# A change to a kernel

A Trainium2 kernel in Tile. Each change is traced through the code before it is run; then its result is given, and at the end why.

## The inputs

From the reference program:

~~~python
D_MODEL = 1024
BATCH = 1
SEQ = 1024
DEPTH = 2
CHUNK = 64
N_EVEN = (DEPTH + 1) // 2
N_ODD = DEPTH // 2
EPS = 1e-6
S5_WIDTH = D_MODEL
S5_GROUP = 16
S5_GROUPS = S5_WIDTH // S5_GROUP
S5_STATE = 64
RET_HEADS = 8
RET_DK = D_MODEL // (2 * RET_HEADS)
RET_DV = D_MODEL // RET_HEADS
RET_QK = RET_HEADS * RET_DK
RET_WIDTH = RET_HEADS * RET_DV
ROPE_BASE = 10000.0
AB_IN = 2 * S5_WIDTH + 2 * RET_QK + 2 * RET_WIDTH
AB_MIX = S5_WIDTH + RET_WIDTH
CONV_WIDTH = D_MODEL
CONV_K = 31
C_IN = 3 * CONV_WIDTH
kernel_name = 'hybrid_s5_retention_conformer_conv'
_drawn_inputs = setup_inputs
def setup_inputs(seed: int = 0) -> dict:
    key = jax.random.key(seed)
    ks = jax.random.split(key, 24)
    f32 = jnp.float32
    nrm = lambda k, shape, s: jax.random.normal(k, shape, f32) * s
    G, N, H = S5_GROUPS, S5_STATE, S5_GROUP
    a_re = -0.5 + nrm(ks[4], (N_EVEN, G, N), 0.01)
    a_im = math.pi * jnp.arange(N, dtype=f32)[None, None, :] + nrm(ks[5], (N_EVEN, G, N), 0.01)
    log_dt = jax.random.uniform(ks[6], (N_EVEN, G), f32, math.log(1e-3), math.log(1e-1))
    return {
        'x': nrm(ks[0], (BATCH, SEQ, D_MODEL), 1.0),
        'norm_g': 1.0 + nrm(ks[1], (DEPTH, D_MODEL), 0.01),
        'final_g': 1.0 + nrm(ks[2], (D_MODEL,), 0.01),
        'w_in_ab': nrm(ks[3], (N_EVEN, D_MODEL, AB_IN), D_MODEL ** -0.5),
        's5_a_re': a_re,
        's5_a_im': a_im,
        's5_log_dt': log_dt,
        's5_b_re': nrm(ks[7], (N_EVEN, G, N, H), (2.0 * H) ** -0.5),
        's5_b_im': nrm(ks[8], (N_EVEN, G, N, H), (2.0 * H) ** -0.5),
        's5_c_re': nrm(ks[9], (N_EVEN, G, H, N), (2.0 * N) ** -0.5),
        's5_c_im': nrm(ks[10], (N_EVEN, G, H, N), (2.0 * N) ** -0.5),
        's5_d': nrm(ks[11], (N_EVEN, S5_WIDTH), 1.0),
        's5_glu_w': nrm(ks[12], (N_EVEN, S5_WIDTH, S5_WIDTH), S5_WIDTH ** -0.5),
        's5_glu_b': nrm(ks[13], (N_EVEN, S5_WIDTH), 0.01),
        'w_out_ab': nrm(ks[14], (N_EVEN, AB_MIX, D_MODEL), AB_MIX ** -0.5),
        'w_in_c': nrm(ks[15], (N_ODD, D_MODEL, C_IN), D_MODEL ** -0.5),
        'conv_w': nrm(ks[16], (N_ODD, CONV_K, CONV_WIDTH), CONV_K ** -0.5),
        'conv_b': nrm(ks[17], (N_ODD, CONV_WIDTH), 0.01),
        'conv_ln_g': 1.0 + nrm(ks[18], (N_ODD, CONV_WIDTH), 0.01),
        'conv_ln_b': nrm(ks[19], (N_ODD, CONV_WIDTH), 0.01),
        'w_out_c': nrm(ks[20], (N_ODD, CONV_WIDTH, D_MODEL), CONV_WIDTH ** -0.5),
    }
def setup_inputs(seed=0):
    import zlib
    import numpy as np
    out = dict(_drawn_inputs(seed))
    spreads = {}
    factors = {'norm_g': 5.542,
     'final_g': 30.85,
     's5_a_re': 64.0,
     's5_a_im': 50.504,
     's5_log_dt': 51.168,
     's5_b_re': 64.0,
     's5_b_im': 64.0,
     's5_c_re': 64.0,
     's5_c_im': 64.0,
     's5_glu_b': 8.0,
     'conv_b': 8.0,
     'conv_ln_g': 49.534,
     'conv_ln_b': 47.93}
    for name, (base, spread) in spreads.items():
        noise = np.random.default_rng([zlib.crc32(name.encode()), seed]).standard_normal(out[name].shape)
        drawn = base * np.exp(spread * noise) if base else spread * noise
        out[name] = __import__('jax').numpy.asarray(drawn.astype(out[name].dtype))
    for name, factor in factors.items():
        out[name] = (out[name] * factor).astype(out[name].dtype)
    return out
~~~

## The kernel

This version passes the check below. Parts that the changes do not touch are left out, as marked.

~~~python
import math
from contextlib import ExitStack, nullcontext, contextmanager
from itertools import chain, islice
import numpy as np
import concourse.bass as bass
import concourse.tile as tile
from concourse import mybir
from concourse.masks import make_identity
F32 = mybir.dt.float32
F32R = mybir.dt.float32r
I32 = mybir.dt.int32
AF = mybir.ActivationFunctionType
# ... lines 13 to 15 left out
P = 128
D = 1024
T = 1024
KB = 8
HALF = 512
# ... lines 21 to 31 left out
TP = 6
# ... lines 33 to 39 left out
class Halves:
    def __init__(self, tiles):
        self.tiles = [t[:].rearrange("p (k n) -> p k n", k=KB // 2) for t in tiles]
    def __getitem__(self, i):
        p, kb, n = i
        return self.tiles[kb // (KB // 2)][p, kb % (KB // 2), n]
class Trunk:
# ... lines 47 to 50 left out
    def pool(self, name, bufs=1, space=None, stack=None, side=None):
# ... lines 52 to 60 left out
    def vec(self, which, kb):
        return self.vecs[:, which * KB + kb: which * KB + kb + 1]
# ... lines 63 to 95 left out
    def wload(self, src, name):
# ... lines 97 to 100 left out
        key, twice = name[:-2], name[:2] in TWICE and name[:-2] + "_1" in self.wnames
        if twice and key in self.lo_d:
            return self.wload_again(src, name, self.lo_d[key])
        tiles = None
# ... lines 105 to 111 left out
    def wload_again(self, src, name, low):
        nc = self.nc
        wf = self.wp.tile([P, D], F32, name=f"wf_{name}", tag="wf", bufs=3)
        wh = self.wp.tile([P, KB, P], F32R, name=f"wh_{name}", tag="wh", bufs=3)
        fl = "p k n -> p (k n)"
        nc.sync.dma_start(wf[:], src.rearrange(fl))
        nc.scalar.copy(wh[:].rearrange(fl), wf[:])
        if name in ("woc3_1", "woc4_1"):
            tiles = [self.op_tile(self.opA, "A1", f"wl{i}_{name}") for i in range(2)]
# ... lines 121 to 123 left out
        wl = self.wp.tile([P, KB, P], F32R, name=f"wl_{name}", tag="wl", bufs=3)
# ... lines 125 to 127 left out
    def wload_f32(self, src, name):
        wf = self.wp.tile([P, D], F32, name=f"wf_{name}", tag="wf", bufs=3)
        self.nc.sync.dma_start(wf[:], src if len(src.shape) == 2 else src.rearrange("p k n -> p (k n)"))
        return wf
    def wload_split(self, wf, name, e):
        wh = self.wp.tile([P, KB, P], F32R, name=f"wh_{name}", tag="wh", bufs=3)
        wl = self.wp.tile([P, KB, P], F32R, name=f"wl_{name}", tag="wl", bufs=3)
        fl = "p k n -> p (k n)"
        self.nc.scalar.copy(wh[:].rearrange(fl), wf[:])
        e.tensor_tensor(wl[:].rearrange(fl), wf[:], wh[:].rearrange(fl).bitcast(F32), op=ALU.subtract)
        return wh, wl
    def wload_sums(self, name):
        i, nb = int(name[1]), int(name[3])
# ... lines 141 to 183 left out
    def weight_low(self, pool, k, tags, bufs, e=None):
        nm, nb, h = ("cb", "ca")[k % 2], k // 4, k // 2 % 2
# ... lines 186 to 196 left out
        nb, c = k // 2, slice(k % 2 * HALF, (k % 2 + 1) * HALF)
# ... lines 198 to 211 left out
    def wload_pieces(self, src, name, pieces, lo):
        nc = self.nc
        wf = self.wp.tile([P, D], F32, name=f"wf_{name}", tag="wf", bufs=3)
        wh = self.wp.tile([P, KB, P], F32R, name=f"wh_{name}", tag="wh", bufs=3)
        wl = self.wp.tile([P, KB, P], F32R, name=f"wl_{name}", tag="wl", bufs=3)
        yield wh, wl
        fl = "p k n -> p (k n)"
        for i in range(pieces):
            c = slice(i * D // pieces, (i + 1) * D // pieces)
            nc.sync.dma_start(wf[:, c], src.rearrange(fl)[:, c])
            h = wh[:].rearrange(fl)[:, c]
            nc.scalar.copy(h, wf[:, c])
            lo[i].tensor_tensor(wl[:].rearrange(fl)[:, c], wf[:, c], h.bitcast(F32), op=ALU.subtract)
# ... lines 225 to 227 left out
        wh, wl = w
# ... lines 229 to 232 left out
    def gemm(self, ps, w, xs, hold=None):
        seq = [(w, xs, kb) for kb in range(KB)]
        self.gemm_seq(ps, seq, hold)
    def gemm_seq(self, ps, seq, hold=None):
# ... lines 237 to 241 left out
    def op_tile(self, pool, tag, name):
        return pool.tile([P, HALF], F32R, name=name, tag=tag)
    def run(self):
        tc, nc, A = self.tc, self.nc, self.A
        self.ps_mm = self.pool("ps_mm", 3, PSUM)
        self.cp = self.pool("cp")
        self.wp = self.pool("wp")
        self.opA = self.pool("opA", 16)
# ... lines 250 to 267 left out
        self.yr_d = dt("yr_d", [D, T])
# ... lines 269 to 279 left out
    def layer0_front(self, st):
# ... lines 281 to 285 left out
        xs = [[None] * KB for _ in range(2)]
        self.plan()
        ssum = ev.tile([P, T], F32, name="ssum")
        self.vecs = self.cp.tile([P, 7 * KB], F32, name="vecs")
        xt = {}
        def squares(kb):
# ... lines 292 to 297 left out
            for h in range(2):
                c = slice(h * HALF, (h + 1) * HALF)
                nc.vector.tensor_tensor(ssum[:, c] if kb == KB - 1 else acc[h][:], acc[h][:], sq[:, c], op=ALU.add)
# ... lines 301 to 304 left out
        for kb in range(KB):
# ... lines 306 to 313 left out
            for h in range(2):
# ... lines 315 to 322 left out
                xh = self.op_tile(self.opA, f"A{h}", f"xh_{kb}_{h}")
                xl = self.op_tile(self.opA, f"A{h}", f"xl_{kb}_{h}")
                nc.scalar.mul(xh[:], t[:, c], g)
                xl_ins = nc.vector.scalar_tensor_tensor(xl[:], t[:, c], g, xh[:].bitcast(F32),
                                                        op0=ALU.mult, op1=ALU.subtract)
                xs[h][kb] = (xh, xl)
            if kb == KB - 2:
                split = xl_ins
        with self.tc.issue_after(split.ins):
            for kb in range(KB):
                squares(kb)
        self.xs = xs
        w2 = [self.wnext(f"u{nb}", ahead=1) for nb in range(2)]
        u01 = [[self.bank(f"mm_u{nb}_{h}", aux=nb == 1 or h == 1) for h in range(2)] for nb in range(2)]
        for kb in range(KB):
            for nb in range(2):
                for h in range(2):
                    self.mm3(u01[nb][h][:], w2[nb], kb, (xs[h][kb][0][:], xs[h][kb][1][:]), kb == 0, kb == KB - 1)
# ... lines 341 to 384 left out
        for nb in range(3):
# ... lines 386 to 397 left out
        for nb in range(5, 8):
# ... lines 399 to 404 left out
        for nb in range(8, 24):
# ... lines 406 to 431 left out
    def square_sum(self, pool, t, nb, h, key, accs):
        nc = self.nc
        tag = "sacc" if nb == 0 else "cs" if (key, nb, h) == ("s1", KB - 1, 0) else "ev"
# ... lines 435 to 438 left out
        elif nb < KB - 1:
# ... lines 440 to 468 left out
    def spread(self, ps, r4, pool, name, tag="dg", bufs=1):
        nb = r4.shape[1]
# ... lines 471 to 477 left out
        nb = n // P
        bank = (lambda nm: banks.tile([P, HALF], F32, name=nm, tag="cn")) if banks else self.bank
        ps = bank(f"{name}_ps")
# ... lines 481 to 492 left out
    def s5_params(self, sp, tp):
# ... lines 494 to 497 left out
        def t(shape=(NP,), dt=F32, keep=None):
# ... lines 499 to 501 left out
            return tp.tile([P, *shape], dt, name=f"s5t{n_[0]}", tag=f"s5t_{'x'.join(map(str, shape))}_{dt}",
# ... lines 503 to 516 left out
        are, aim, ldt = prm[:, 0, :], prm[:, 1, :], prm[:, 2, :]
        br, bi = load("s5_br", (NP, 16), tp), load("s5_bi", (NP, 16), tp)
# ... lines 519 to 545 left out
        live = t()
# ... lines 547 to 662 left out
        x2 = [tp.tile([P, 2, NP, 16], F32, name=f"s5bb{i}", tag="sq", bufs=2) for i in range(2)]
# ... lines 664 to 673 left out
    def outer(self, B, o_r, o_i, ar, ai, br, bi, view, op_r=ALU.subtract, op_i=ALU.add):
# ... lines 675 to 773 left out
        ps = [self.bank(f"y{g2}_{B}") for g2 in range(2)]
# ... lines 775 to 886 left out
    def ret_values(self, vp):
# ... lines 888 to 908 left out
        spare = [tuple(vp.tile([P, HALF], F32R, name=f"xt{q}{kb}") for q in "hl") for kb in range(4)]
        xs = {1: self.xs[0][:4], 2: self.xs[0][4:], 3: self.xs[1][4:], 6: fetch(2, x12), 7: fetch(3, spare)}
# ... lines 911 to 939 left out
    def ret_heads(self, pair, K, Q, qadds, V, turned):
# ... lines 941 to 943 left out
        for hf in range(2):
# ... lines 945 to 949 left out
            self.last_kt = v.tensor_tensor(kt[:, 4 * hf:4 * hf + 4, :], ps[:].rearrange("p (b d) -> p b d", b=4),
                                           kd.unsqueeze(1).broadcast_to([P, 4, P]), op=ALU.mult)
        with self.tc.issue_after(self.last_kt.ins):
# ... lines 953 to 989 left out
        if pair == 2:
            self.masked_2 = self.masked[1]
        gts = []
        for hh in range(2):
            h = 2 * pair + hh
            gt = rp.tile([P, T], F32, name=f"grl_{h}", tag="grl", bufs=3)
            with self.tc.issue_after(self.masked[0].ins):
                nc.sync.dma_start(gt[:], self.gr_d[h * P:(h + 1) * P])
            gts.append(gt)
        todo = []
        for hf in range(2):
            pss = [self.bank(f"ro{hf}_{2 * pair + hh}") for hh in range(2)]
            def products():
                for b4 in range(4):
                    b = 4 * hf + b4
                    for hh in range(2):
                        r = slice(64 * hh, 64 * hh + 64)
                        if b:
                            yield nc.tensor.matmul(pss[hh][:, b4 * P:(b4 + 1) * P], Q[r, b * P:(b + 1) * P],
                                                   S[r, b, :], start=b4 == (hf == 0), stop=False)
                for hh in range(2):
                    for b4 in range(4):
                        b = 4 * hf + b4
                        yield nc.tensor.matmul(pss[hh][:, b4 * P:(b4 + 1) * P], sc[hh][:, b, :],
                                               V(pair, b, hh), start=False, stop=b4 == 3)
            last_ro = self.chained(products())
            ons = []
            for hh in range(2):
                h, ps = 2 * pair + hh, pss[hh]
                st6 = rp.tile([P, 4, 6], F32, name=f"st_{h}_{hf}", tag="bst", bufs=2)
                mv = rp.tile([P, 4, 2], F32, name=f"mv_{h}_{hf}", tag="bmv", bufs=2)
                for b4 in range(4):
                    v.bn_stats(st6[:, b4, :], ps[:, b4 * P:(b4 + 1) * P])
                    v.bn_aggr(mv[:, b4, :], st6[:, b4, :])
                rs = rp.tile([P, 4], F32, name=f"rs_{h}_{hf}", tag="brs", bufs=2)
                self.last_rs = self.rsqrt(rs[:], mv[:, :, 1], eps=self.reps[:, h:h + 1])
                on = rp.tile([P, 4, P], F32, name=f"on_{h}_{hf}", tag="on", bufs=3)
                for b4 in range(4):
                    v.tensor_scalar(on[:, b4, :], ps[:, b4 * P:(b4 + 1) * P], mv[:, b4, 0:1],
                                                   rs[:, b4:b4 + 1], op0=ALU.subtract, op1=ALU.mult)
                ons.append(on)
            todo.append(ons)
            for hb in ((), (0, 1))[hf]:
                for hh in (1, 0):
                    tp = self.bank(f"rt{hb}_{2 * pair + hh}")
                    last_ro = self.chained((nc.tensor.transpose(tp[:, b4 * P:(b4 + 1) * P], todo[hb][hh][:, b4, :],
                                                                self.ident[:]) for b4 in (3, 2, 1, 0)), last_ro)
                    c = slice(hb * HALF, (hb + 1) * HALF)
                    v.tensor_tensor(gts[hh][:, c], tp[:], gts[hh][:, c], op=ALU.mult)
        for hh in range(2):
            h = 2 * pair + hh
            nc.sync.dma_start(self.yr_d[h * P:(h + 1) * P], gts[hh][:])
    def split(self, src, hi, lo, eng, behind=None):
        self.nc.scalar.copy(hi[:], src)
        with self.tc.issue_after(behind.ins) if behind else nullcontext():
            eng.tensor_tensor(lo[:], src, hi[:].bitcast(F32), op=ALU.subtract)
    def layer0_back_and_layer1(self, st):
        nc, A = self.nc, self.A
        v, gp = nc.vector, nc.gpsimd
        lp = self.lp
        opB = self.pool("opB", 16, stack=st)
        self.ps_aux = self.pool("ps_aux1", 1, PSUM, stack=st)
        ps_cv = self.pool("ps_cv", 2, PSUM, stack=st)
        hs = lambda h: slice(h * HALF, (h + 1) * HALF)
        rows = lambda k: slice(k * P, (k + 1) * P)
        def quarter(name, srcs, h, tag, behind=None, e=v):
            res = []
            for kb, src in enumerate(srcs):
                if tag == "wf":
                    if kb % 2 == 0:
                        f2 = self.wp.tile([P, 2, HALF], F32, name=f"{name}f{kb}", tag="wf", bufs=3)
                    f = f2[:, kb % 2, :]
                else:
                    f = lp.tile([P, HALF], F32, name=f"{name}f{kb}", tag="tp", bufs=TP)[:]
                nc.sync.dma_start(f, src)
                a, b = (self.op_tile(self.opA, f"A{h}", f"{name}{q}{kb}") for q in "hl")
                self.split(f, a, b, e, behind)
                res.append((a, b))
            return res
        def y_quarter(k, h, *at):
            return quarter(f"y{k + 1}{h + 1}", [self.yn_d[rows(4 * k + kb), hs(h)] for kb in range(4)], *at)
        def t_quarter(i, *at):
# ... lines 1072 to 1078 stand in the diff
            for k in islice(left, n):
                self.weight_low(lp, k, (("u", "u"), ("u", "u")), 5, gp)
        SIDE, FREE = ("cs", "pilot", "cq", "sq"), ("xs", "xs", "sacc", "dg")
        def kept_tile(name, tag):
            return lp.tile([P, HALF], F32, name=name, tag=tag, bufs=2 if tag == "xs" else 1)
        def part(i, b, w, ps, start=False, stop=False):
            wh, wl = (t[:].rearrange("p (a k) n -> p a k n", a=2)[:, b % 2] for t in w)
            for k, (xh, xl) in enumerate(yq[i]):
                for m, (l, r) in enumerate(((wh, xh), (wh, xl), (wl, xh))):
                    self.last_mm = nc.tensor.matmul(ps, l[:, k, :], r[:], start=start and k == m == 0,
                                                    stop=stop and k == 3 and m == 2, skip_group_check=True)
        def gated(nb, h, src, sg):
            yg = lp.tile([P, HALF], F32, name=f"yg{nb}_{h}", tag="ld", bufs=2)
            nc.sync.dma_start(yg[:], self.gs_d[rows(nb), hs(h)])
            yn = lp.tile([P, HALF], F32, name=f"yn{nb}_{h}", tag="ev", bufs=3)
            nc.sync.dma_start(yn[:], self.yn_d[rows(nb), hs(h)])
            gp.tensor_tensor(yg[:], yg[:], yn[:], op=ALU.mult)
            nc.scalar.activation(sg[:], src, AF.Tanh, scale=0.5, bias=hgb[:, nb:nb + 1])
            end = v.scalar_tensor_tensor(sg[:], sg[:], 1.0, yg[:], op0=ALU.add, op1=ALU.mult)
            if h == 0:
                a, b = (self.op_tile(opB, "B0", f"ys{q}{nb}") for q in "hl")
                nc.scalar.mul(a[:], sg[:], 0.5)
                end = v.scalar_tensor_tensor(b[:], sg[:], 0.5, a[:].bitcast(F32), op0=ALU.mult, op1=ALU.subtract)
                ys0[nb], sg0[nb] = (a, b), sg
                return end
            yr1 = lp.tile([P, HALF], F32, name=f"yr1_{nb}", tag="tp", bufs=TP)
            nc.sync.dma_start(yr1[:], self.yr_d[rows(nb), hs(1)])
# ... lines 1106 to 1111 stand in the diff
            ps = {b: self.bank(f"mm_glu1_{b}", aux=False) for b in bs}
            w = self.wnext(f"G1_{j}")
            for b in bs:
                part(1, b, w, ps[b][:], start=True)
                m1[b] = kept_tile(f"gm1_{b}", SIDE[b])
                nc.scalar.copy(m1[b][:], ps[b][:])
            w = self.wnext(f"G2_{j}")
            for b in bs:
                part(2, b, w, ps[b][:], stop=True)
                gated(b, 0, ps[b][:], lp.tile([P, HALF], F32, name=f"sg{b}_0", tag="u", bufs=5))
        yq[6] = t_quarter(2, 1, "tp", self.last_kt, gp)
        yq[7] = t_quarter(3, 1, "tp", self.masked[0])
        ps = [self.bank(f"mm_glu6_{b}", aux=b == 3) for b in range(4)]
        for i in (6, 7, 4):
            if i == 7:
                yq[4] = t_quarter(4, 0, "tp")
                yq[5] = t_quarter(1, 0, "tp", None, gp)
            if i == 4:
                yq[3] = y_quarter(1, 1, 1, "tp", None, gp)
            for j in range(2):
                w = self.wnext(f"G{i}_{j}")
                for b in (2 * j, 2 * j + 1):
                    part(i, b, w, ps[b][:], start=i == 6, stop=i == 4)
                    if i == 6:
                        v.tensor_tensor(ps[b][:], ps[b][:], m1[b][:], op=ALU.add)
                        u2[b] = kept_tile(f"gu2_{b}", FREE[b])
                        nc.scalar.copy(u2[b][:], ps[b][:])
                    elif i == 7:
                        u3[b] = kept_tile(f"gu3_{b}", SIDE[b])
                        nc.scalar.copy(u3[b][:], ps[b][:])
                    else:
                        gated(4 + b, 0, ps[b][:], opB.tile([P, HALF], F32, name=f"sg{4 + b}_0", tag="B1"))
        ps = [ps_cv.tile([P, HALF], F32, name=f"mm_glu5_{b}", tag=("cv", "cn")[b // 2]) for b in range(4)]
        for i in (5, 3):
            for j in range(2):
                w = self.wnext(f"G{i}_{j}")
# ... lines 1148 to 1164 stand in the diff
            return xt
        hx = [None, None]
        accs, kept = {}, {}
        def x1_done(i, nb, h, ps, xt, x0=None):
            t = lp.tile([P, HALF], F32, name=f"x1_{nb}_{h}", **({"tag": "xs", "bufs": 2} if i == KB - 1 else
                                                                {"tag": "ev", "bufs": 3}))
            if i == KB - 1:
                kept[h] = nb, t
            v.tensor_tensor(t[:], ps[:], xt[:], op=ALU.add)
            if x0 is not None:
                gp.tensor_tensor(t[:], t[:], x0[:], op=ALU.add)
            nc.sync.dma_start(self.x1_d[rows(nb), hs(h)], t[:])
            self.square_sum(lp, t, i, h, "s1", accs)
        def x_tile(nb, h, tag="ld"):
            return x_load(A["xT"][nb, :, hs(h)], f"xr{nb}_{h}", tag)
        def side(name, nb):
# ... lines 1181 to 1187 stand in the diff
                    t2 = [operand(f"t2{kb}", "A1", t2f[kb][:]) for kb in range(KB)]
                if (i, nb) == (2, 0):
                    t3 = [operand(f"t3{kb}", "B0", t3f[kb][:]) for kb in range(KB)]
                if (i, nb) == (6, 0):
                    t4 = []
                    for kb in range(KB):
                        f = yr_load("yr0g", kb, 0)
                        v.tensor_tensor(f[:], f[:], t2f[kb][:], op=ALU.subtract)
                        t4.append(operand(f"t4{kb}", "A0", f[:]))
                w = self.wnext(f"p{i}_{nb}")
                ps = self.bank(f"mm_w{i}{nb}", aux=False)
                self.gemm(ps[:], w, {1: ys0, 2: yr0, 6: t2, 7: t3, 4: t4}[i])
                if i == 1:
                    m1[nb] = side("m1", nb)
                    nc.scalar.copy(m1[nb][:], ps[:])
                elif i == 2:
                    x1_done(nb, nb, 0, ps, m1[nb], x_tile(nb, 0))
                elif i == 6:
                    t = u2[nb] = lp.tile([P, HALF], F32, name=f"u2_{nb}", tag="u", bufs=5)
                    v.tensor_tensor(t[:], ps[:], m1.pop(nb)[:], op=ALU.add)
                elif i == 7:
                    t, t2x = lp.tile([P, HALF], F32, name=f"u3_{nb}", tag="u", bufs=5), u2.pop(nb)
                    v.tensor_tensor(t[:], ps[:], t2x[:], op=ALU.add)
                    u3[nb] = side("u3x", nb)
                    gp.tensor_tensor(u3[nb][:], t[:], x_tile(nb + 4, 0, "xs")[:], op=ALU.add)
                    with self.at(100500):
                        for z, r in ((t2x, nb), (t, nb + 4)):
                            gp.tensor_tensor(z[:], z[:], x_tile(r, 1)[:], op=ALU.add)
# ... lines 1216 to 1222 stand in the diff
                        f = yr_load("yr1f", kb, 1)
                        v.tensor_tensor(f[:], f[:], t2f[kb][:], op=ALU.subtract)
                        self.t1.append(operand(f"t1{kb}", "A1", f[:]))
                if (i, nb) == (7, 3):
                    self.yr1 = [operand(f"yr1{kb}", "B1", yr_load("yr1g", kb, 1)[:]) for kb in range(KB)]
        def w_out_rest(nb, hold=None, hold3=None):
            w = self.wnext(f"p5_{nb}")
            ps = self.bank(f"mm_w5{nb}", aux=False)
            self.gemm(ps[:], w, self.t1, hold)
            x1_done(2 * nb, nb + 4, 1, ps, x_load(self.ux_d[rows(nb + 4)], f"uxl{nb + 4}"))
            t = lp.tile([P, HALF], F32, name=f"u4_{nb}", tag="dg", bufs=1)
            v.tensor_tensor(t[:], ps[:], x_load(self.ux_d[rows(nb)], f"uxl{nb}")[:], op=ALU.add)
            w = self.wnext(f"p3_{nb}")
            ps = self.bank(f"mm_w3{nb}", aux=False)
            self.gemm(ps[:], w, self.yr1, hold3)
            x1_done(2 * nb + 1, nb, 1, ps, t)
        def h1(h):
            rp = self.rstd(accs[("s1", h)], lp, f"r1_{h}")
            res = []
            for kb in range(KB):
                t = (opB.tile([P, HALF], F32, name=f"x1n{kb}_{h}", tag="B1") if h else
                     lp.tile([P, HALF], F32, name=f"x1n{kb}_{h}", **({"tag": "u", "bufs": 5} if kb < 5 else
                                                                     {"tag": "tp", "bufs": TP})))
                n = t if h else ps_cv.tile([P, HALF], F32, name=f"xn{kb}_{h}", tag="cv")
                if kept[h][0] == kb:
                    t = kept[h][1]
                else:
                    nc.sync.dma_start(t[:], self.x1_d[rows(kb), hs(h)])
                v.tensor_tensor(n[:], t[:], rp[:], op=ALU.mult)
                a, b = (self.op_tile(self.opA, f"A{h}", f"h1{q}{kb}_{h}") for q in "hl")
                g = self.vec(V_NG1, kb)
                nc.scalar.mul(a[:], n[:], g)
                v.scalar_tensor_tensor(b[:], n[:], g, a[:].bitcast(F32), op0=ALU.mult, op1=ALU.subtract)
                res.append((a, b))
            hx[h] = res
        PADW = CONV_K - 1
        ub = [[None] * 8 for _ in range(2)]
        tail = lp.tile([P, 8, PADW], F32, name="utail")
        def ab(h):
            for nb in range(8):
                wb = self.wnext(f"cb{nb}_{h}")
                pb = self.bank(f"mm_b{nb}_{h}", aux=False)
                with self.tc.issue_after(self.last_mm.ins) if nb == 1 else nullcontext():
                    self.gemm(pb[:], wb, hx[h])
                sg = lp.tile([P, HALF], F32, name=f"sb{nb}_{h}", tag="ev", bufs=3)
                nc.scalar.activation(sg[:], pb[:], AF.Tanh, scale=0.5)
                wa = self.wnext(f"ca{nb}_{h}")
                pa = self.bank(f"mm_a{nb}_{h}", aux=False)
                self.gemm(pa[:], wa, hx[h])
                u = lp.tile([P, PADW + HALF], F32, name=f"u{nb}_{h}", tag="u", bufs=5)
                if h == 0:
                    gp.memset(u[:, :PADW], 0.0)
                else:
                    nc.scalar.copy(u[:, :PADW], tail[:, nb, :])
                v.scalar_tensor_tensor(u[:, PADW:], sg[:], 1.0, pa[:], op0=ALU.add, op1=ALU.mult)
                if h == 0:
                    nc.scalar.copy(tail[:, nb, :], u[:, HALF:])
                ub[h][nb] = u
        def gates(halves, nbs, hold={}):
            for nb in nbs:
                wg = self.wnext(f"cg{nb}_{halves[0]}")
                for h in halves:
                    pg = self.bank(f"mm_g{nb}_{h}", aux=False)
                    self.gemm(pg[:], wg, hx[h], hold.get(nb) if len(halves) == 1 else None)
                    sg = lp.tile([P, HALF], F32, name=f"sgg{nb}_{h}", tag="ev", bufs=3)
                    nc.scalar.activation(sg[:], pg[:], AF.Silu)
                    nc.sync.dma_start(self.gs_d[rows(nb), hs(h)], sg[:])
        cw = lp.tile([P, 8, CONV_K], F32, name="convw")
        nc.sync.dma_start(cw[:], A["conv_w"])
        with self.tc.issue_after(glu_end.ins):
            v.tensor_scalar(cw[:], cw[:], 0.5, None, op0=ALU.mult)
        cv = [[None] * 8 for _ in range(2)]
        zs = [[None] * 8 for _ in range(2)]
        NT = self.TAPS
        pilot = [None, None]
        def conv(h, n2):
            accs_, outs, us, s0s = [], [], [], []
            late = h == 0 and n2 == 0
            for nb in (n2, n2 + 1):
                u = ub[h][nb]
                with self.at(105000 + 100000 * h + 100 * nb):
                    s0 = lp.tile([P, HALF], F32, name=f"tp{nb}_{h}_0", tag="tp", bufs=TP)
                    nc.scalar.activation(s0[:], u[:, 0:HALF], AF.Identity, scale=cw[:, nb, 0:1],
                                         bias=self.vec(V_CB, nb))
                    for k in range(1, NT[h]):
                        sk = lp.tile([P, HALF], F32, name=f"tp{nb}_{h}_{k}", tag="tp", bufs=TP)
# ... lines 1309 to 1317 left out
                outs.append(opB.tile([P, HALF], F32, name=f"co{nb}_{h}", tag="B0"))
# ... lines 1319 to 1342 left out
        def csquare(h, nb):
            sq = (self.opA.tile([P, HALF], F32, name=f"cvq{nb}_{h}", tag="A1") if h else
# ... lines 1345 to 1367 left out
        def conv_norm(h):
# ... lines 1369 to 1389 left out
            self.spread(Dp[:], d4, lp, f"cD_{h}", *(("tp", TP) if h else ("dg", 1)))
# ... lines 1391 to 1393 left out
            for nb in range(8):
# ... lines 1395 to 1403 left out
                g = lp.tile([P, HALF], F32, name=f"gl{nb}_{h}", **({"tag": "tp", "bufs": TP} if h else
                                                                   {"tag": "ld", "bufs": 2}))
                with self.tc.issue_after(self.low_load["ca1"].ins) if h == 0 and nb < 2 else nullcontext():
                    nc.sync.dma_start(g[:], self.gs_d[rows(nb), hs(h)])
                e.tensor_tensor(z[:], g[:], z[:], op=ALU.mult)
                pt = (self.opA, "A1") if h and nb == 7 else (opB, f"B{1 - h}")
                a, b = (self.op_tile(*pt, f"z{q}{nb}_{h}") for q in "hl")
                self.split(z[:], a, b, e)
# ... lines 1412 to 1414 left out
        def w_out_c(h, nb, cols, hold=None):
            w = self.wnext(f"woc{nb}_{h}")
            tag, bufs = ("tp", TP) if h and nb > 4 else ("ld", 2)
            xt = lp.tile([P, HALF], F32, name=f"x1l{nb}_{h}", tag=tag, bufs=bufs)
            with self.tc.issue_after(self.early_low.ins) if h and nb > 4 else nullcontext():
                nc.sync.dma_start(xt[:], self.x1_d[rows(nb), hs(h)])
            t = self.opA.tile([P, HALF], F32, name=f"x2_{nb}_{h}", tag=f"A{h}")
# ... lines 1422 to 1424 left out
            def part(c):
# ... lines 1426 to 1430 left out
                if 0 < nb < KB - (h == 1):
# ... lines 1432 to 1436 left out
        def final_norm(h, c):
# ... lines 1438 to 1440 left out
            rp = self.rstd([final[h][nb][1][:, c] for nb in ((0, KB - 1) if h else (0,))], lp, f"rf_{h}_{c.start}",
                           *((IDLE, ps_cv) if end else ()))
            for nb in range(8):
# ... lines 1444 to 1450 left out
                if n == HALF:
                    e.tensor_tensor(t[:], t[:], (R if e is gp else rp)[:], op=ALU.mult)
                    nc.sync.dma_start(self.out[rows(nb), c0:c0 + n], t[:])
# ... lines 1454 to 1525 left out
def _blocks(w):
    n = w.shape[1] // P
    return np.ascontiguousarray(w.reshape(KB, P, n, P).transpose(2, 1, 0, 3))
# ... lines 1529 to 1550 left out
def layout(inp):
# ... lines 1552 to 1554 left out
    A["xT"] = inp["x"][0].T.reshape(KB, P, T)
# ... lines 1556 to 1561 left out
    A["w_v"] = wv.transpose(3, 0, 2, 1, 4).reshape(8, P, KB, P)
    wg = inp["s5_glu_w"][0][s5p][:, s5p].reshape(2, 4, P, 2, 2, 2, P)
    A["w_g"] = wg.transpose(3, 0, 4, 2, 5, 1, 6).reshape(8, P, KB, P)
# ... lines 1565 to 1568 left out
    col = lambda v: v.reshape(KB, P).T
# ... lines 1570 to 1572 left out
    A["conv_w"] = inp["conv_w"][0].reshape(CONV_K, KB, P).transpose(2, 1, 0)
# ... lines 1574 to 1607 left out
~~~

## The check

Each version is built for the chip and then run in the instruction-level simulator with its race detector on. The run must end, and the outputs must be finite and agree with the reference within bounds. A version can fail by a data race, a semaphore race, a deadlock, NaN or inf, wrong values, a read of memory that it has not written, or a refusal by the build. The simulator fills memory that was never written with NaN and refuses most reads of bytes that still belong to an earlier tile. Tile gives a tile its slot at its first write; tiles of one tag take their slots in the order in which the code first writes them, while other ready work may be reordered; a deadlock over slots is found when the kernel is built.

## Change 1, to the kernel above

~~~diff
--- before.py
+++ after.py
@@ -1072,7 +1072,7 @@
             return quarter(f"yt{i}", [self.yt_d[i][kb] for kb in range(4)], *at)
         hgb = self.cp.tile([P, KB], F32, name="hgb")
         v.tensor_scalar(hgb[:], self.vecs[:, V_GLUB * KB:(V_GLUB + 1) * KB], 0.5, None, op0=ALU.mult)
-        yq = {1: y_quarter(0, 0, 0, "wf", self.masked_2), 2: y_quarter(1, 0, 0, "wf", self.masked_2)}
+        yq = {1: y_quarter(0, 0, 0, "wf", self.masked_2), 2: y_quarter(1, 0, 0, "wf", self.last_kt)}
         ys0, sg0, t2f, t3f = {}, {}, {}, {}
         left = iter(range(LOWS, 32))
         def lows(n):
@@ -1106,6 +1106,14 @@
             t3f[nb], t2f[nb] = (opB.tile([P, HALF], F32, name=f"{n}_{nb}", tag="B1") for n in ("t3f", "t2f"))
             v.scalar_tensor_tensor(t3f[nb][:], sg[:], -0.5, yr1[:], op0=ALU.mult, op1=ALU.add)
             return v.scalar_tensor_tensor(t2f[nb][:], sg0.pop(nb)[:], 0.5, t3f[nb][:], op0=ALU.mult, op1=ALU.add)
+        def operand(name, tag, f):
+            a, b = (self.op_tile(opB if tag[0] == "B" else self.opA, tag, f"{name}{q}") for q in "hl")
+            self.split(f, a, b, v)
+            return a, b
+        def yr_load(name, kb, h):
+            f = lp.tile([P, HALF], F32, name=f"{name}{kb}", tag="tp", bufs=TP)
+            nc.sync.dma_start(f[:], self.yr_d[rows(kb), hs(h)])
+            return f
         m1, u2, u3 = {}, {}, {}
         for j in range(2):
             bs = (2 * j, 2 * j + 1)
@@ -1148,17 +1156,11 @@
                 for b in (2 * j, 2 * j + 1):
                     part(i, b, w, ps[b][:], start=i == 5, stop=i == 3)
                     nb = b + 4 * (i == 5)
-                    t = lp.tile([P, HALF], F32, name=f"sg{nb}_1", tag="tp", bufs=TP)
-                    v.tensor_tensor(t[:], ps[b][:], (u3 if i == 5 else u2)[b][:], op=ALU.add)
+                    t = (u3 if i == 5 else u2)[b]
+                    v.tensor_tensor(t[:], ps[b][:], t[:], op=ALU.add)
                     glu_end = gated(nb, 1, t[:], t)
-        def operand(name, tag, f):
-            a, b = (self.op_tile(opB if tag[0] == "B" else self.opA, tag, f"{name}{q}") for q in "hl")
-            self.split(f, a, b, v)
-            return a, b
-        def yr_load(name, kb, h):
-            f = lp.tile([P, HALF], F32, name=f"{name}{kb}", tag="tp", bufs=TP)
-            nc.sync.dma_start(f[:], self.yr_d[rows(kb), hs(h)])
-            return f
+            if i == 5:
+                yr0 = [operand(f"yr0{kb}", "A0", yr_load("yr0f", kb, 0)[:]) for kb in range(4)]
         def x_load(src, name, tag="ld"):
             xt = lp.tile([P, HALF], F32, name=name, tag=tag, bufs=2)
             nc.sync.dma_start(xt[:], src)
@@ -1181,7 +1183,7 @@
             return lp.tile([P, HALF], F32, name=f"{name}{nb}", tag=SIDE[nb], bufs=1)
         def w_out_first():
             nc.scalar.activation(self.warm[:], self.ones[:, 0:1], AF.Sqrt)
-            yr0 = [operand(f"yr0{kb}", "A0", yr_load("yr0f", kb, 0)[:]) for kb in range(KB)]
+            yr0.extend(operand(f"yr0{kb}", "A0", yr_load("yr0f", kb, 0)[:]) for kb in range(4, KB))
             m1, u2, u3, t2, t3, t4 = {}, {}, {}, None, None, None
             for i, nb in P_ORDER:
                 if (i, nb) == (1, 2):
@@ -1216,7 +1218,7 @@
                             nc.sync.dma_start(self.ux_d[rows(r)], z[:])
                 else:
                     x1_done(nb + 4, nb + 4, 0, ps, u3.pop(nb))
-                lows(1 if i in (1, 2) else 0)
+                lows(1 if i in (2, 6) else 0)
                 if (i, nb) == (6, 3):
                     self.t1 = []
                     for kb in range(KB):
~~~

### Trace

1. The diff, hunk by hunk.
 - Hunk 1: the low-part subtracts of `yq[2]` issue behind `self.last_kt` instead of `self.masked_2` (VectorE order; tags "wf", "A0").
 - Hunk 2: `operand` and `yr_load` are defined earlier, with unchanged bodies.
 - Hunk 3: the second-half GLU sum goes in place into the `u3`/`u2` tiles (SIDE and FREE tags) instead of a new "tp" tile. After `i == 5`, `yr0` for kb 0 to 3 is built (tags "tp", "A0").
 - Hunk 4: `w_out_first` extends `yr0` with kb 4 to 7.
 - Hunk 5: `lows` runs at stages 2 and 6 instead of 1 and 2 (tag "u", 5 slots).

2. Hunk 1. Could the new edge point backward? `self.last_kt = v.tensor_tensor(kt...` is set in `ret_heads`, and `masked_2` is kept there at `pair == 2`, so the heads are traced before this point. The edge runs from older to newer work. Four "wf" tiles pass through 3 slots: y11f0, y11f2, y12f0, y12f2. The first is released by subtracts tied only to `masked_2`. No older instruction needs a later one, so no cycle forms.

3. Hunk 2. The helpers use `opB`, `self`, `lp`, `rows`, `hs` and `v`, all bound before them. `yr0` is now a local of the outer function, and `yr0.extend(` in the closure rebinds nothing. The generator is consumed at once, giving 4 + 4 = 8 entries for `gemm`.

4. Hunk 3, the sum. For i=5, b=0: nb=4, and `t` is `gu3_0` in "cs", holding stage 7's partial. `v.tensor_tensor(t[:], ps[b][:], t[:], ...)` takes one PSUM input and one SBUF fp32 input and writes the same elements it reads, which is legal for VectorE. For i=3, b=3: nb=3, and `gu2_3` sits in "dg". Are the tiles needed unchanged afterwards? Each b is read once per list, and `w_out_first` starts fresh dictionaries. The next SIDE claimant, `side("m1", nb)`, comes after all of `gated`, whose final reads free the slot.

5. Hunk 3, the early `yr0`. Tag "A0" has 16 slots. `yq[1]` and `yq[2]` fill them, then `yq[4]` and `yq[5]` replace those. By the end of i=5, the matmuls reading `yq[4]` (stage 4) and `yq[5]` are already in program order. Eight `yr0` tiles take freed slots, and kb 4 to 7 take the other eight. "tp" loses the eight `sg` tiles and gains four short-lived loads in 6 slots. The yr_d rows were written by `nc.sync.dma_start(self.yr_d[...` in the heads, traced earlier. No starvation there.

6. Hunk 5. Which "u" tiles live at stage 6? `u2[nb] = lp.tile(... tag="u", bufs=5)` is written at each nb, and its first reader is stage 7's `v.tensor_tensor(t[:], ps[:], t2x[:], ...)`. `lows(1...)` calls `weight_low` with `(("u", "u"), ("u", "u"))`. Its body and P_ORDER are left out. The pair of tags indicates two "u" tiles per call, such as a load and a split part.

7. Can stages 6 and 7 alternate? Printed reuse puts stage 1 before (2,0), where "B0" is refilled, and stage 2 before (6,0), where "A0" is refilled. At (6,3) "A1" is refilled, so stage 6 ends there. Nothing printed fixes whether 7 starts earlier, though the grouping of the others points to four 6s and then four 7s.

8. Stage 6 by hand, under that grouping.
 - nb=0: u2_0 plus two low tiles, 3 of 5.
 - nb=2: three `u2` plus two, 5 of 5.
 - nb=3: four `u2`, one slot left. The low pair takes it for its first tile, and its second waits.
 - A `u2` slot is freed only after stage 7 reads it while writing `u3_0`, which is also tagged "u" and comes after that second low tile in write order. `u3_0` therefore cannot take a slot first.
 The result is a circular wait over five slots. Before the change, stages 1 and 2 held no `u2` tiles, and stage 7's peak of 4 + 1 fits exactly.

9. Does `lows` run dry first? LOWS is not printed; the old version made the same number of calls if each stage has four nb, so a call at (6,3) remains likely.

10. Weighing. Hunks 1 to 4 are closed by program order and released slots. The one serious place is "u" at (6,3): four held partials plus a two-tile low split against 5 slots. The cycle would be found at build and come before any run. It rests on left-out definitions, so doubt remains. The forecast is a slot deadlock.

Verdict before the run: it deadlocks (chance of passing: 46 in 100).

### Result

The version deadlocked.

~~~text
DeadlockException: Deadlock detected!
Tile xr6_0_7395 (needed by I-7396, InstDMACopy from kernel.py::1166) is waiting for a slot of tag 'xs' of pool 'l1' (bufs=2); all of that tag's slots are held by xr4_0_7305, xr5_0_7350.
Tile xr1_1_7353 (needed by I-7354, InstDMACopy from kernel.py::1166) is waiting for a slot of tag 'ld' of pool 'l1' (bufs=2); all of that tag's slots are held by xr0_1_7308, xr4_1_7312.
Tile lh_31_7210 (needed by I-7212, InstTensorCopy from kernel.py::191) is waiting for a slot of tag 'u' of pool 'l1' (bufs=5); all of that tag's slots are held by lf_31_7209, u2_0_7088, u2_1_7128, u2_2_7168, u2_3_7207.
Tile mm_w73_7412 (needed by I-7413, InstMatmult from kernel.py::230) is waiting for a slot of tag 'mm' of pool 'ps_mm' (bufs=3); all of that tag's slots are held by mm_w70_7277, mm_w71_7322, mm_w72_7367.
Tile wh_p4_2_7501 (needed by I-7503, InstTensorCopy from kernel.py::136) is waiting for a slot of tag 'wh' of pool 'wp' (bufs=3); all of that tag's slots are held by wh_p4_0_7363, wh_p4_1_7408, wh_p7_3_7318.
Tile wf_p3_0_7610 (needed by I-7611, InstDMACopy from kernel.py::130) is waiting for a slot of tag 'wf' of pool 'wp' (bufs=3); all of that tag's slots are held by wf_p4_2_7499, wf_p4_3_7536, wf_p5_0_7573.
If the tiles on a line above must be live at the same time, raise bufs= for their tag or give some of them another tag.
  line 1606, in kernel: with tile.TileContext(nc, schedule_with_timeline_sim=True) as tc:
~~~

## Trying a fix

Step 8 found this: `lh_31` waits for tag "u" (bufs=5), held by `lf_31` and `u2_0` to `u2_3`. The 'xs', 'ld' and 'mm' lines likely follow from the stalled `u3_0`. The low call at (6,3) must move to a place without four partials; (1,3) had one before.

~~~diff
--- before.py
+++ after.py
@@ -1219,5 +1219,5 @@
                 else:
                     x1_done(nb + 4, nb + 4, 0, ps, u3.pop(nb))
-                lows(1 if i in (2, 6) else 0)
+                lows(1 if i == 2 or (i, nb) == (1, 3) or (i == 6 and nb < 3) else 0)
                 if (i, nb) == (6, 3):
                     self.t1 = []
~~~

The eight calls remain: one at (1,3), four at stage 2, three at stage 6. The fullest point is (6,2), with three `u2` tiles plus `lf` and `lh`, exactly 5. That pair drains without help from stage 7, so `u2_3` and then `u3_0` get slots. The low at (1,3) stands where a call stood before. The risk is a later fault in another tag, hidden by this deadlock, such as one from the early `yr0`; a pass is more likely. Chance of passing: 80 in 100.

The patched version passed the check.

The run confirms that the patched version builds and passes; it was not run on a chip. The patch cures the fault for the check, and gives up only the low call at (6,3), with one added at (1,3). `lows` takes its numbers from `left` in order, so each split runs one call earlier: number 31, which hung at (6,3), now runs at (6,2). "The low call at (6,3) must move" is too strong: a sixth "u" slot is the message's own alternative, though its space was not tested. That the pair at (6,2) drains without stage 7 was a guess at the left-out `weight_low`; the first message bears it out, since `u2_3` and `lf_31` had taken slots and no earlier low tile held one.

## Why change 1 failed

The deciding rule is Tile's slot order, given with the check: tiles of one tag are first written in code order, so a later tile of a tag cannot pass an earlier one that waits for a slot. The kernel before change 1 was protected by calling `lows` only at stages 1 and 2, before any `u2` partial was written.

On a chip. The build stops while the instructions are being ordered, so no program exists and nothing reaches a chip.

The trace in hindsight. The forecast was right, and steps 6 to 8 decided it. The message does not name `u3_0`; its place behind the waiting low tile follows from the order of first writes.

Step 8's "stage 7's peak of 4 + 1 fits exactly" holds for the kernel before the change and for the patched one, whose stage 7 is thus as full as (6,2): after the fourth `u2`, `u3_0` takes the fifth slot, and `u3_1` waits until `t2x` or `u3_0` has passed its `x_tile(r, 1)` add and its store.

Step 2 misnames two tiles: `y_quarter(1, 0, ...)` builds its names from `f"y{k + 1}{h + 1}"`, so they are `y21f0` and `y21f2`, not y12f0 and y12f2. The count of four tiles in three slots is unaffected.

Steps 6, 7 and 9 rested on left-out `weight_low`, `P_ORDER` and `LOWS`. The message settles the two-tile guess and shows that four partials were live together. The patched version keeps hunks 1 to 4, which supports their closing, though no run tested any of them alone.

To carry over. When a call that allocates from a shared tag is moved to another stage of a loop, count the tiles of that tag still live at each call there, and check whether freeing them needs a later tile of the same tag.
